# A change to a kernel

A Trainium2 kernel in raw Bass. Each change is traced through the code before it is run; then its result is given, and at the end why.

## The inputs

From the reference program:

~~~python
D_MODEL = 1024
BATCH = 1
SEQ = 1024
DEPTH = 2
GRID_W = 64
EPS = 1e-6
A_HEADS = 8
A_HEAD_DIM = D_MODEL // 16
A_WIDTH = A_HEADS * A_HEAD_DIM
CONV_WIDTH = 3
B_GROUPS = 4
B_GROUP_DIM = D_MODEL // 8
B_WIDTH = B_GROUPS * B_GROUP_DIM
EVEN_IN = 4 * A_WIDTH + 2 * B_WIDTH
EVEN_MIX = A_WIDTH + B_WIDTH
HEAD_DIM = 128
N_HEADS = D_MODEL // HEAD_DIM
N_KV_HEADS = N_HEADS // 4
Q_WIDTH = N_HEADS * HEAD_DIM
KV_WIDTH = N_KV_HEADS * HEAD_DIM
ODD_IN = 2 * Q_WIDTH + 2 * KV_WIDTH
ROPE_THETA = 10000.0
Q_BLOCK = 128
N_EVEN = (DEPTH + 1) // 2
N_ODD = DEPTH // 2
DEPTH_2 = 1
D_MIX = 2 * D_MODEL
D_POOL = D_MIX // 2
D_MLSTM = D_MIX - D_POOL
POOL_WINDOWS = (2, 4, 8, 16)
N_POOL_GROUPS = len(POOL_WINDOWS)
POOL_GROUP_DIM = D_POOL // N_POOL_GROUPS
N_HEADS_2 = 4
HEAD_DIM_2 = D_MLSTM // N_HEADS_2
QKV_BLOCK = 4
N_QKV_BLOCKS = D_MLSTM // QKV_BLOCK
CONV_WIDTH_2 = 5
CHUNK = 128
N_DIRS = 2
NEG_INF = -1e30
_drawn_inputs = setup_inputs
def setup_inputs(seed=0):
    out = dict(first_inputs(seed))
    for name, value in second_inputs(seed + 1).items():
        if name != "x":
            out[name + "_2"] = value
    return out
def setup_inputs(seed=0):
    import zlib
    import numpy as np
    out = dict(_drawn_inputs(seed))
    spreads = {}
    factors = {'norm_odd': 8.0, 'q_gain': 8.0, 'k_gain': 8.0, 'conv_b_2': 4.996}
    for name, (base, spread) in spreads.items():
        noise = np.random.default_rng([zlib.crc32(name.encode()), seed]).standard_normal(out[name].shape)
        drawn = base * np.exp(spread * noise) if base else spread * noise
        out[name] = __import__('jax').numpy.asarray(drawn.astype(out[name].dtype))
    for name, factor in factors.items():
        out[name] = (out[name] * factor).astype(out[name].dtype)
    return out
~~~

## The kernel

This version passes the check below. Parts that the changes do not touch are left out, as marked.

~~~python
from contextlib import ExitStack
import numpy as np
import concourse.bass as bass
from concourse import mybir
P = 128
S = 1024
D = 1024
KT = D // P
HALF = 512
EPS = 1e-6
F32 = mybir.dt.float32
F32R = mybir.dt.float32r
# ... lines 13 to 21 left out
SCORE_SCALE = float(P) ** -0.5
# ... lines 23 to 70 left out
    half, cols = block_slot(block_index(u) + k // QUAD)
# ... lines 72 to 102 left out
    def link(instruction, semaphore=None):
        semaphore = step if semaphore is None else semaphore
        instruction.then_inc(semaphore, 1)
        count[id(semaphore)] = count.get(id(semaphore), 0) + 1
        eng.wait_ge(semaphore, count[id(semaphore)])
# ... lines 108 to 111 left out
def build(nc, x_t, weight_units, channel_params, ident_in, dft_d, dft_s, rope, edge, block_mask,
          qkv_blocks, gate_w, gate_b, pool_w, out):
    ctx = ExitStack()
    with ctx:
# ... lines 116 to 145 left out
        eps_col = keep("eps_col", [P, 1])
        eps2_col = keep("eps2_col", [P, 1])
        ln_ahead = keep("ln_ahead", [P, 1])
# ... lines 149 to 333 left out
        rstd_f = keep("rstd_f", [P, S])
        sq_f = keep("sq_f", [P, 2, S])
        acc_f = keep("acc_f", [P, S])
        pair = [ctx.enter_context(nc.psum_tensor(f"pair{i}", [P, S], F32)) for i in range(2)]
        aux = ctx.enter_context(nc.psum_tensor("aux", [P, 4 * HALF], F32))
# ... lines 339 to 355 left out
        sq_ready, stat_done, rstd_ready = sem("sq_ready"), sem("stat_done"), sem("rstd_ready")
        acc_ready = sem("acc_ready")
# ... lines 358 to 412 left out
        out_made = sem("out_made")
        pool_out = sem("pool_out")
        factor = aux[:, 3 * HALF:4 * HALF]
# ... lines 416 to 532 left out
        def _(sp):
# ... lines 534 to 620 left out
            sp.wait_ge(rstd_ready, 4)
# ... lines 622 to 771 left out
            sp.dma_start(rstd_f[:, :], r_dram).then_inc(r_loaded, 16)
# ... lines 773 to 797 left out
        def _(pool):
# ... lines 799 to 855 left out
                    src = w_raw[:, (u + 1) % RAW, HALF:S]
                else:
                    pool.wait_ge(w_loaded[u % RAW], 16 * (u // RAW + 1))
                    src = w_raw[:, u % RAW, 0:HALF] if name == "P1" else w_raw[:, u % RAW, HALF:S]
                if at < 4:
                    pool.wait_ge(unit_done, FAST - 1 + half)
                else:
                    pool.wait_ge(product_done, at - 2 if at - RING_STEP in (0, 1, 2) else at - 3)
                pool.tensor_copy(hi, src).then_inc(w_hi_done, 1)
                if name not in SUM_OF:
                    pool.wait_ge(w_hi_done, FAST + at + 1)
                    pool.tensor_tensor(lo, src, hi, ALU.subtract).then_inc(block_made, 1)
            for u in range(2, FAST):
                split(u)
            block(0, "P1")
            for q in range(PAIRS):
                if q >= 1:
                    block(q, "P1")
                    block(q - 1, "P4")
                block(q, "P5")
                block(q, "P6")
                block(q, "P2")
                block(q, "P7")
                block(q, "P3")
            block(PAIRS - 1, "P4")
            def block2(p, name):
                s, i = SECOND[p], ORDER2.index(name)
                half, cols = slot_of(p, name)
                hi, lo = w_hi[:, half, cols], w_lo[:, half, cols]
                if name in LOW_ORDER2:
                    pool.wait_ge(sum_made, 4 * PAIRS + 4 * p + SUM_OF[name] + 1)
                    src = w_sum[:, SUM_OF[name] % 3, :]
                elif name == "P4":
                    pool.wait_ge(w_loaded[(s + 1) % RAW], 16 * ((s + 1) // RAW + 1))
                    src = w_raw[:, (s + 1) % RAW, HALF:S]
                else:
                    pool.wait_ge(w_loaded[s % RAW], 16 * (s // RAW + 1))
                    src = w_raw[:, s % RAW, 0:HALF] if name == "P1" else w_raw[:, s % RAW, HALF:S]
                pool.wait_ge(*block_read[block_index(s) + i - 4])
                pool.tensor_copy(hi, src).then_inc(w_hi_done, 1)
                if name not in LOW_ORDER2:
                    pool.wait_ge(w_hi_done, cast_at(p, name))
                    pool.tensor_tensor(lo, src, hi, ALU.subtract).then_inc(block_made if name == "P1" else w_split, 1)
            for u in range(BASE[1], BASE[5]):
                if u in SECOND:
                    for name in ORDER2:
                        block2(SECOND.index(u), name)
                        if SECOND.index(u) == LAST_MZ and name == "P2":
                            mask(0)
                elif not in_pair(u):
                    split(u)
            for u in range(BASE[5], BASE[5] + 2):
                split(u)
            def scaled(h, n, d):
                c = n if d == 0 else CH - 1 - n
                cols = slice(c * P, (c + 1) * P)
                if n in (1, CH // 2):
                    half = n // (CH // 2)
                    pool.wait_ge(gr_loaded[half], 16 * NDIR * (h + 1))
                if n >= 3:
                    pool.wait_ge(ab_done, sums_before(h, n - 2, d) + 1)
                elif h >= 1:
                    pool.wait_ge(ab_done, sums_before(h - 1, CH - n, d) + 1)
                pool.tensor_tensor(cq[:, n % 2, d, :, :], c_rows[:, 2 * h:2 * h + 2, cols],
                                   g_rep[:, d, cols].unsqueeze(1).broadcast_to([P, 2, P]),
                                   ALU.mult).then_inc(cq_ready, 1)
            pool.wait_ge(m_done, 1)
            for h in range(MH):
                pool.wait_ge(row_in[h], ROW_IN[h])
                if h >= 1 and h + 1 < MH:
                    mask(h + 1)
                for n in range(1, CH):
                    for d in range(NDIR):
                        scaled(h, n, d)
                    if h == 0 and n == 2:
                        mask(1)
            for u in range(BASE[5] + 2, UNITS):
                if u in SECOND:
                    for name in ORDER2:
                        block2(SECOND.index(u), name)
# ... lines 936 to 942 stand in the diff
        def _(pe):
            def unit(u, job, hi, lo, layer, kt0=0, wait_operand=False, first=True, last=True, slots=None, read=None, between=None,
                     beside=None):
                pe.wait_ge(w_split, plain(u + 1))
                if first and job >= 2:
                    pe.wait_ge(pair_free[bank(job)], job // 2)
                for k in range(KT):
                    if wait_operand:
                        pe.wait_ge(op_ready, OP0[layer] + kt0 + k + 1)
                    mm = unit_tile(u, job, hi, lo, k, kt0, first, last, slots)
                    if k == KT - 1:
                        mm.then_inc(unit_done, 1)
                    elif read is not None:
                        mm.then_inc(read, 1)
                    if between is not None and k == KT // 2 - 1:
                        between()
                    if beside is not None:
                        beside(k)
            def unit_tile(u, job, hi, lo, k, kt0=0, first=True, last=True, slots=None):
                acc = space(job)
                khi = slots[kt0 + k] if slots else kt0 + k
                klo = LO_SLOT[kt0 + k] if slots else kt0 + k
                wh = weight_tile(w_hi, u, k)
                wl = weight_tile(w_lo, u, k)
                for n, (w, x, kx) in enumerate(((wh, hi, khi), (wh, lo, klo), (wl, hi, khi))):
                    for half in range(2):
                        cols = slice(half * HALF, (half + 1) * HALF)
                        mm = pe.matmul(acc[:, cols], w, x[:, kx, cols],
                                       start=(first and k == 0 and n == 0),
                                       stop=(last and k == KT - 1 and n == 2))
                return mm
            def high_products(u, k, hi, slot, acc=None, first=True):
                acc = pair[bank(u)] if acc is None else acc
                for w in (w_hi, w_lo):
                    for half in range(2):
                        cols = slice(half * HALF, (half + 1) * HALF)
                        pe.matmul(acc[:, cols], weight_tile(w, u, k), hi[:, slot, cols],
                                  start=(first and k == 0 and w is w_hi), stop=False)
            def low_products(u, k, lo, last, acc=None, kt0=0):
                acc = pair[bank(u)] if acc is None else acc
                for half in range(2):
                    cols = slice(half * HALF, (half + 1) * HALF)
                    mm = pe.matmul(acc[:, cols], weight_tile(w_hi, u, k), lo[:, kt0 + k, cols],
                                   start=False, stop=(last and k == KT - 1))
                return mm
            def first_pair(u, layer, hi, lo, slots=tuple(range(KT)), last=True, free=None, between=None, begun=0,
                           acc=None, ahead=KT // 2):
                pe.wait_ge(w_split, plain(u + 1))
                pe.wait_ge(pair_free[bank(u)], u // 2)
                for k in range(begun, KT):
                    pe.wait_ge(hi_ready, OP0[layer] + k + 1)
                    high_products(u, k, hi, slots[k], acc)
                pe.wait_ge(w_split, plain(u + 2))
                pe.wait_ge(pair_free[bank(u + 1)], (u + 1) // 2)
                if free is not None:
                    free()
                for k in range(ahead):
                    high_products(u + 1, k, hi, slots[k])
                for k in range(KT):
                    pe.wait_ge(op_ready, OP0[layer] + k + 1)
                    mm = low_products(u, k, lo, last, acc)
                mm.then_inc(unit_done, 1)
                if between is not None:
                    between()
                for k in range(ahead, KT):
                    high_products(u + 1, k, hi, slots[k])
                for k in range(KT):
                    mm = low_products(u + 1, k, lo, last)
                mm.then_inc(unit_done, 1)
            def norm_stats(n, acc, o):
                pe.wait_ge(acc_ready, (KT - 1) * (n + 1))
                for half in range(2):
                    cols = slice(half * HALF, (half + 1) * HALF)
                    mm = pe.matmul(o[:, cols], ones[:, :], acc[:, cols], start=True, stop=True)
                mm.then_inc(stat_done, 1)
            def part_sums(made, hi, lo, o):
                pe.wait_ge(part_lo, made)
                for half in range(2):
                    cols = slice(half * HALF, (half + 1) * HALF)
                    pe.matmul(o[:, cols], ones_r[:, :], hi[:, cols], start=True, stop=False)
# ... lines 1023 to 1042 left out
            def last_rows(u, hi, lo):
# ... lines 1044 to 1047 left out
                def first_stats():
                    pe.wait_ge(acc_ready, (KT - 1) * 3 + KT - 2)
                    half_stats(0, acc_f, sq_f[:, (KT - 1) % 2, :], aux[:, 0:S])
                half_products(u, u, 1, hi, lo, KT, True, True, between=first_stats).then_inc(half_done, 1)
                half_products(u + 1, u + 1, 1, hi, lo, KT, True, True).then_inc(half_done, 1)
                pe.wait_ge(acc_ready, (KT - 1) * 3 + KT - 1)
                half_stats(1, acc_f, sq_f[:, (KT - 1) % 2, :], aux[:, 0:S])
# ... lines 1055 to 1081 left out
            def fft_channels(j):
                pe.wait_ge(parts_ready, j + 1)
                if j == 0:
                    pe.wait_ge(tables_in, 48)
                    pe.wait_ge(rstd_ready, 1)
# ... lines 1087 to 1166 left out
            for g in range(KV_HEADS):
# ... lines 1168 to 1172 left out
                if g == 0:
                    pe.wait_ge(rstd_ready, 2)
# ... lines 1175 to 1337 left out
            def gates(t, which):
                if which == 0:
                    if t == 0:
                        pe.wait_ge(rstd_ready, 4)
# ... lines 1342 to 1617 left out
        def _(act):
# ... lines 1619 to 1623 left out
            def square(n, k, x, sq, acc):
                if k >= 3:
                    act.wait_ge(acc_ready, (KT - 1) * n + k - 2)
                link(act.activation(acc[:, :] if k == 0 else sq[:, k % 2, :], x[:, k, :], ACT.Square),
                     sq_ready)
            def gained(k, x, gain, hi):
                link(act.activation(hi[:, k, :], x[:, k, :], ACT.Copy, scale=col(gain, k)), hi_ready)
            def norm_ahead(bias=eps_col):
                link(act.activation(ln_ahead[:, :], bias[:, :], ACT.Ln, bias=bias[:, :]))
            def norm_rstd(count, sums, rstd, bias=eps_col):
                act.wait_ge(stat_done, count)
                link(act.activation(rstd[:, :], sums, ACT.Ln, bias=bias[:, :], scale=1.0 / D))
                link(act.activation(rstd[:, :], rstd[:, :], ACT.Exp, scale=-0.5), rstd_ready)
# ... lines 1637 to 1652 left out
            link(act.activation(ln_ahead[:, :], eps_col[:, :], ACT.Copy))
            act.wait_ge(par_in, 16)
            act.wait_ge(x_first, 16)
            link(act.activation(op_hi[:, 0, 0:HALF], xa[:, 0, 0:HALF], ACT.Copy, scale=col("norm_even", 0)), x_half_hi)
            act.wait_ge(x_loaded[0], 16)
            link(act.activation(op_hi[:, 0, HALF:S], xa[:, 0, HALF:S], ACT.Copy, scale=col("norm_even", 0)), hi_ready)
# ... lines 1659 to 1663 left out
            norm_ahead()
            act.wait_ge(op_ready, QUAD)
            for k in range(QUAD):
                link(act.activation(xa[:, k, HALF:S], xa[:, k, HALF:S], ACT.Copy, scale=col("norm_even", k)), copied)
# ... lines 1668 to 1675 left out
            link(act.activation(cmb_hi[:, 0], cmb_raw[:, 0], ACT.Copy, scale=-1.0), copied)
# ... lines 1677 to 1751 left out
            act.wait_ge(acc_ready, (KT - 1) * 2)
            link(act.activation(sums_a_hi[:, :], acc_a[:, :], ACT.Copy), part_hi)
            norm_ahead()
# ... lines 1755 to 1765 left out
            def head_rstd():
                link(act.activation(rstd_b[:, :], rstd_b[:, :], ACT.Exp, scale=-0.5), qrstd)
            def head_ln(src, cols):
                link(act.activation(rstd_b[:, cols], src, ACT.Ln, bias=eps_col[:, :], scale=1.0 / P))
# ... lines 1770 to 1805 left out
            def exponentials(t):
# ... lines 1807 to 1809 left out
                link(act.activation(prob[:, t % 2, :], aux[:, (t % 2) * S:(t % 2 + 1) * S], ACT.Exp,
                                     bias=stat_b[:, t % 2, 0:1], scale=SCORE_SCALE,
# ... lines 1812 to 1858 left out
            for k in range(KT):
                act.wait_ge(x_done, KT + k + 1)
                link(act.activation(op_hi[:, k, :], xc[:, k, :], ACT.Copy, scale=gain_both[:, k:k + 1]), hi_ready)
                square(2, k, xc, sq_c, acc_c)
            act.wait_ge(acc_ready, (KT - 1) * 3)
            link(act.activation(sums_g_hi[:, :], acc_g[:, :], ACT.Copy), part_hi)
            link(act.activation(sums_c_hi[:, :], acc_c[:, :], ACT.Copy), part_hi)
            norm_ahead(eps2_col)
            act.wait_ge(stat_done, 3)
            link(act.activation(rstd_g[:, :], aux[:, S:2 * S], ACT.Ln, bias=eps2_col[:, :], scale=1.0 / D))
            act.wait_ge(stat_done, 4)
            link(act.activation(rstd_c[:, :], aux[:, 0:S], ACT.Ln, bias=eps_col[:, :], scale=1.0 / D))
            link(act.activation(rstd_g[:, :], rstd_g[:, :], ACT.Exp, scale=-0.5), rstd_ready)
            link(act.activation(rstd_c[:, :], rstd_c[:, :], ACT.Exp, scale=-0.5), rstd_ready)
# ... lines 1873 to 1885 left out
            def block_scaled(rows, k):
# ... lines 1887 to 1889 left out
                link(act.activation(part, part, ACT.Copy, scale=col_k), t_scaled)
# ... lines 1891 to 1927 left out
            link(act.activation(gate_rows[:, :], aux[0:16, 2 * HALF:4 * HALF], ACT.Identity,
                                 bias=gb_sb[:, :]), gate_ready)
# ... lines 1930 to 1948 left out
            link(act.activation(l_in[:, :], l_in[:, :], ACT.Exp, scale=-1.0))
            link(act.activation(l_in[:, :], l_in[:, :], ACT.Ln, bias=ones[0:NDIR * MH * CH, 0:1]), row_act)
# ... lines 1951 to 1975 left out
            def gate_factors():
                act.wait_ge(row_dve, 3)
                for out, src, scale in ((low_tok, m_seq, -1.0), (gr_tok, f_exp, 1.0), (key_tok, i_exp, 1.0)):
                    link(act.activation(out[d0, :], src[d0, :], ACT.Exp, scale=scale))
                    link(act.activation(out[d1, :], src[d1, ::-1], ACT.Exp, scale=scale))
                link(act.activation(dec_tok[:, :], dec_sum[:, :], ACT.Exp))
# ... lines 1982 to 2002 left out
            def weigh_keys(h, m):
# ... lines 2004 to 2009 left out
                link(act.activation(k_w[:, ks // 2 % 2, d, :], k_tok[:, h % 2, c, :], ACT.Copy, scale=g_tok[:, c, r:r + 1]),
                     kw_ready)
            def decayed(h, q):
# ... lines 2013 to 2019 left out
                link(act.activation(bm_b[:, d, cols], bm_b[:, d, cols], ACT.Exp,
                                     bias=g_tok[:, c, r:r + 1]), e_ready)
            def factor_ln(h):
                act.wait_ge(bn_ready, h + 1)
                link(act.activation(rstd_h[:, :], bn2[:, h % 2, :, 1], ACT.Ln, bias=eps_col[:, :]))
            def factor_exp(h):
                link(act.activation(rstd_h[:, :], rstd_h[:, :], ACT.Exp, scale=-0.5), rh_ready)
# ... lines 2027 to 2045 left out
            def norm_step(h, c):
                if c == 0:
                    act.wait_ge(shift_ready, h + 1)
                link(act.activation(h_tok[h][:, c, :], h_tok[h][:, c, :], ACT.Identity,
                                     bias=shift_h[:, c:c + 1], scale=rstd_h[:, c:c + 1]))
                if c == CH - 1:
                    signal(ln_done)
            def out_skip(h, i):
# ... lines 2054 to 2060 left out
                link(act.activation(out_buffer(h)[:, i, :], c_rows[:, n, :], ACT.Copy, scale=col("skip", n)),
# ... lines 2062 to 2073 left out
                                     ACT.Copy), acp_ready)
            weigh_keys(0, 0)
            weigh_keys(0, 1)
            for h in range(MH):
                for m in range(NDIR * CH):
                    kh, km = (h, m + 2) if m + 2 < NDIR * CH else (h + 1, m + 2 - NDIR * CH)
                    if kh < MH and km < NDIR * (CH - 1):
                        weigh_keys(kh, km)
                    sum_copy(h, m)
                    if h + 1 < MH and PREP_FROM <= m < PREP_FROM + PREP:
                        take(h + 1, m - PREP_FROM)
                    if h >= 1 and m == FACTOR_AT[h][0]:
                        factor_ln(h - 1)
                    if h >= 1 and m == FACTOR_AT[h][1]:
                        factor_exp(h - 1)
                    if h >= 1 and m in LN_AT[h]:
                        for c in LN_AT[h][m]:
                            norm_step(h - 1, c)
                    if h >= 1 and m in SKIP_AT[h]:
                        out_skip(h - 1, SKIP_AT[h].index(m))
                    if h == LAST and m in EARLY_HI:
                        y3_hi(EARLY_HI[m])
                    if h + 1 < MH and m in DECAY_AT[h]:
                        for q in range(*DECAY_AT[h][m]):
                            decayed(h + 1, q)
            for k in range(4, KT):
                y3_hi(k)
            for i in range(2):
                out_skip(MH - 1, i)
            link(act.activation(ln_ahead[:, :], eps_col[:, :], ACT.Ln, bias=eps_col[:, :]))
            factor_ln(MH - 1)
            factor_exp(MH - 1)
            for c in range(CH):
                norm_step(MH - 1, c)
            def partial_row(e):
                u = BASE[5] + e
                act.wait_ge(unit_done, plain(u + 1))
                act.wait_ge(op_ready, OP0["y3"] + e + 1)
                link(act.activation(xf[:, e, :], pair[bank(u)][:, :], ACT.Copy), skip_ready)
                signal(pair_free[bank(u)])
            def block3_hi(n, name):
                act.wait_ge(t_summed, T_SUMMED0 + T3 + n + 1)
                for t in range(2):
                    act.wait_ge(y_stored[t], stored("y3", 2 * KT - 2 + t))
                link(act.activation(t3_hi[:, T_SLOT[name]], t3_raw[:, T_SLOT[name]], ACT.Copy), t_hi_made)
            def partial_pair(p):
                e = SECOND[p] - BASE[5]
                act.wait_ge(op_ready, OP0["y3"] + min(e + 2, KT))
                product_copy2(p, "P1", xf[:, e, 0:HALF])
                product_copy2(p, "P5", xf[:, e + 1, HALF:S])
                if p > PAIR3:
                    y3_hi(KT)
                product_copy2(p, "P6", xf[:, e, HALF:S])
            act.wait_ge(h_done, NDIR * CH * MH)
            act.wait_ge(upd_done, NDIR * (CH - 1) * MH)
            partial_row(0)
            partial_row(1)
            block3_hi(0, "P5")
            block3_hi(1, "P7")
            partial_row(2)
            block3_hi(2, "P6")
            block3_hi(3, "P4")
            partial_row(3)
            partial_pair(PAIR3)
            partial_pair(PAIR3 + 1)
            for k in range(KT + 1, 2 * KT):
                y3_hi(k)
            for k in range(KT - 2):
                act.wait_ge(x_done, 2 * KT + k + 1)
                square(3, k, xf, sq_f, acc_f)
            def half_square(k, half):
                cols = slice(half * HALF, (half + 1) * HALF)
                act.wait_ge(x_done, 2 * KT + k + 1 + 2 * half)
                if half == 0:
                    act.wait_ge(acc_ready, (KT - 1) * 3 + k - 2)
                link(act.activation(sq_f[:, k % 2, cols], xf[:, k, cols], ACT.Square), sq_ready)
            for half in range(2):
                cols = slice(half * HALF, (half + 1) * HALF)
                if half == 0:
                    half_square(KT - 2, half)
# ... lines 2154 to 2160 stand in the diff
                            half_square(KT - 2, 1)
# ... lines 2162 to 2170 stand in the diff
            def low_part(lo, full, hi, done):
                link(dve.tensor_tensor(lo, full, hi, ALU.subtract), done)
            def gained_low(k, x, gain, op0, hi, lo):
                dve.wait_ge(hi_ready, op0 + k + 1)
                link(dve.scalar_tensor_tensor(out=lo[:, k, :], in0=x[:, k, :], scalar=gain,
                                              in1=hi[:, k, :], op0=ALU.mult, op1=ALU.subtract), op_ready)
            def low(k, full, op0, hi=None, lo=None):
                dve.wait_ge(hi_ready, op0 + k + 1)
                low_part((op_lo if lo is None else lo)[:, k, :], full,
                         (op_hi if hi is None else hi)[:, k, :], op_ready)
            def accumulate(n, k, sq, acc, weighted=None):
                dve.wait_ge(sq_ready, KT * n + k + 1)
                if weighted is not None:
                    if k == 0:
                        link(dve.tensor_scalar(weighted[:, :], acc[:, :], gain2[:, 0:1], None, ALU.mult))
                    else:
                        link(dve.scalar_tensor_tensor(out=weighted[:, :], in0=sq[:, k % 2, :],
                                                      scalar=gain2[:, k:k + 1], in1=weighted[:, :],
                                                      op0=ALU.mult, op1=ALU.add))
                if k >= 1:
                    link(dve.tensor_tensor(acc[:, :], acc[:, :], sq[:, k % 2, :], ALU.add), acc_ready)
            def free(unit_no):
                signal(pair_free[bank(unit_no)])
            link(dve.memset(ones[:, :], 1.0), ready0)
            link(dve.memset(eps_col[:, :], EPS), ready0)
            link(dve.memset(eps2_col[:, :], EPS * EPS), ready0)
            link(dve.tensor_copy(ones_r[:, :], ones[:, :]))
            link(dve.memset(u_pad[:, 0:1], 0.0))
            link(dve.memset(u_pad[:, S + 1:S + 2], 0.0))
            dve.wait_ge(par_in, 16)
            final = par[:, PARAMS["final_norm"]:PARAMS["final_norm"] + KT]
            link(dve.tensor_tensor(gain2[:, :], final, final, ALU.mult))
            link(dve.tensor_scalar(gain2[:, :], gain2[:, :], EPS, None, ALU.add))
            link(dve.tensor_tensor(gain_both[:, :], final,
                                   par[:, PARAMS["norm_in"]:PARAMS["norm_in"] + KT], ALU.mult))
            for half, (made, done) in enumerate(((x_half_hi, x_half_op), (hi_ready, op_ready))):
                cols = slice(half * HALF, (half + 1) * HALF)
                dve.wait_ge(made, 1)
                link(dve.scalar_tensor_tensor(out=op_lo[:, 0, cols], in0=xa[:, 0, cols], scalar=col("norm_even", 0),
                                              in1=op_hi[:, 0, cols], op0=ALU.mult, op1=ALU.subtract), done)
            for k in range(1, KT):
                gained_low(k, xa, col("norm_even", k), 0, op_hi, op_lo)
            for k in range(KT):
                accumulate(0, k, sq_a, acc_a)
            def gained_sum(out, k, cols, other, op):
                link(dve.scalar_tensor_tensor(out=out, in0=xa[:, k, cols], scalar=col("norm_even", k), in1=other,
                                              op0=ALU.mult, op1=op))
            left, right = slice(0, HALF), slice(HALF, S)
            for k in range(QUAD):
                dve.wait_ge(copied, k + 1)
                gained_sum(cmb_raw[:, 0, k, :], k, left, xa[:, k, right], ALU.subtract)
            signal(cmb_summed)
            for k in range(QUAD):
                gained_sum(cmb_raw[:, 1, k, :], QUAD + k, right, xa[:, k, right], ALU.subtract)
            signal(cmb_summed)
            for k in range(QUAD):
                gained_sum(xa[:, k, right], QUAD + k, right, cmb_raw[:, 0, k, :], ALU.add)
            signal(cmb_summed)
            for k in range(QUAD):
                gained_sum(xa[:, QUAD + k, left], QUAD + k, left, xa[:, k, right], ALU.subtract)
            signal(cmb_summed)
            dve.wait_ge(copied, QUAD + 1)
            link(dve.scalar_tensor_tensor(out=cmb_lo[:, 0], in0=cmb_raw[:, 0], scalar=-1.0, in1=cmb_hi[:, 0],
                                          op0=ALU.mult, op1=ALU.subtract), cmb_low)
            def weight_sum(q, n):
                u = FAST + 2 * q
                e0, e1 = w_raw[:, u % RAW, :], w_raw[:, (u + 1) % RAW, :]
                if n == 0:
                    dve.wait_ge(w_loaded[u % RAW], 16 * (u // RAW + 1))
                    dve.wait_ge(w_loaded[(u + 1) % RAW], 16 * ((u + 1) // RAW + 1))
                    link(dve.tensor_tensor(w_sum[:, 0, :], e1[:, 0:HALF], e1[:, HALF:S], ALU.add), sum_made)
                elif n == 1:
                    link(dve.tensor_tensor(w_sum[:, 1, :], w_sum[:, 0, :], e0[:, 0:HALF], ALU.subtract), sum_made)
                elif n == 2:
                    link(dve.tensor_tensor(w_sum[:, 2, :], e0[:, 0:HALF], e1[:, 0:HALF], ALU.subtract), sum_made)
                else:
                    link(dve.tensor_tensor(w_sum[:, 0, :], e0[:, HALF:S], w_sum[:, 1, :], ALU.subtract), sum_made)
            def sum_low_part(q, name):
                at = place(q, name)
                half, cols = ring(at) // 2, slice(ring(at) % 2 * HALF, (ring(at) % 2 + 1) * HALF)
# ... lines 2251 to 2253 left out
            dve.wait_ge(rstd_ready, 1)
# ... lines 2255 to 2261 left out
            def fold_parts(j):
# ... lines 2263 to 2270 left out
                def combine(dst, a, scale, b, op, done=None):
                    link(dve.scalar_tensor_tensor(out=dst, in0=a, scalar=scale, in1=b, op0=ALU.mult, op1=op), done)
# ... lines 2273 to 2408 left out
            dve.wait_ge(rstd_ready, 2)
# ... lines 2410 to 2482 left out
            def normalise(t):
                dve.wait_ge(exp_done, t + 1)
                link(dve.reciprocal(stat_b[:, t % 2, 3:4], stat_b[:, t % 2, 1:2]))
# ... lines 2486 to 2646 left out
            dve.wait_ge(rstd_ready, 3)
# ... lines 2648 to 2915 left out
            def denominators(h, n):
# ... lines 2917 to 2922 left out
                link(dve.reciprocal(part[:, 1, :], part[:, 0, :]))
# ... lines 2924 to 3032 left out
                pair_sum(PAIR3, n)
            for name in ("P7", "P6", "P4"):
                block3_sum(name)
            block3_low("P5")
            pair_low(PAIR3, "P5")
            block3_low("P6")
            pair_low(PAIR3, "P6")
            block3_low("P7")
            pair_sum(PAIR3, 3)
            block3_low("P4")
            pair_low(PAIR3, "P7")
            pair_low(PAIR3, "P3")
            pair_c11(PAIR3, partial_rows(PAIR3))
            for n in range(2):
                pair_sum(PAIR3 + 1, n)
            pair_c22(PAIR3, partial_rows(PAIR3))
            pair_sum(PAIR3 + 1, 2)
            pair_low(PAIR3 + 1, "P5")
            pair3_first_row(PAIR3)
            pair_low(PAIR3 + 1, "P6")
            pair3_second_row(PAIR3)
            pair_sum(PAIR3 + 1, 3)
            pair_low(PAIR3 + 1, "P7")
            pair_low(PAIR3 + 1, "P3")
            pair_c11(PAIR3 + 1, partial_rows(PAIR3 + 1))
            for k in range(8, 10):
                y_low(k)
            pair_c22(PAIR3 + 1, partial_rows(PAIR3 + 1))
            y_low(10)
            pair3_first_row(PAIR3 + 1)
            y_low(11)
            pair3_second_row(PAIR3 + 1)
            for k in range(12, 16):
                y_low(k)
            dve.wait_ge(r_loaded, 16)
            def residual(k):
                dve.wait_ge(x_loaded[k], 64)
                if k < QUAD:
                    dve.wait_ge(skip_ready, 2 * MH + k + 1)
                link(dve.scalar_tensor_tensor(out=x_row[:, :], in0=x_row[:, :], scalar=col("final_norm", k),
                                       in1=rstd_f[:, :], op0=ALU.mult, op1=ALU.mult))
                link(dve.tensor_tensor(xf[:, k, :], xf[:, k, :], x_row[:, :], ALU.add), shift_ready)
            def whole_sum(k):
                u = BASE[5] + KT + k
                dve.wait_ge(unit_done, plain(u + 1))
                link(dve.tensor_tensor(xf[:, k, :], pair[bank(u)][:, :], xf[:, k, :], ALU.add), x_done)
                signal(pair_free[bank(u)])
            def half_sum(k, half):
                cols = slice(half * HALF, (half + 1) * HALF)
                dve.wait_ge(half_done, 2 * half + k - KT + 3)
                link(dve.tensor_tensor(xf[:, k, cols], pair[bank(BASE[5] + KT + k)][:, cols],
                                       xf[:, k, cols], ALU.add), x_done)
            def half_accumulate(half):
                cols = slice(half * HALF, (half + 1) * HALF)
                dve.wait_ge(sq_ready, KT * 4 - 1 + 2 * half)
                link(dve.tensor_tensor(acc_f[:, cols], acc_f[:, cols], sq_f[:, (KT - 2) % 2, cols], ALU.add), acc_ready)
            RESIDUAL_AT = ((1, 2), (3, 4), (5, 6), (7,), (), ())
            residual(0)
            for k in range(KT - 2):
                if k >= 1:
                    accumulate(3, k - 1, sq_f, acc_f)
                whole_sum(k)
                for n in RESIDUAL_AT[k]:
                    residual(n)
            accumulate(3, KT - 3, sq_f, acc_f)
            half_sum(KT - 2, 0)
            half_accumulate(0)
            half_sum(KT - 1, 0)
            def final(half, k):
                cols = slice(half * HALF, (half + 1) * HALF)
                link(dve.scalar_tensor_tensor(out=xf[:, k, cols], in0=xf[:, k, cols], scalar=col("norm_out", k),
                                       in1=rstd_f[:, cols], op0=ALU.mult, op1=ALU.mult), out_made)
            dve.wait_ge(rstd_ready, 5)
            for k in range(2):
                final(0, k)
            half_sum(KT - 2, 1)
            for k in range(2, KT - 4):
                final(0, k)
            half_accumulate(1)
            half_sum(KT - 1, 1)
# ... lines 3113 to 3118 stand in the diff
                                                  in1=factor, op0=ALU.mult, op1=ALU.mult), out_made)
def _tables():
    f = np.float32
    n = np.arange(P)
    ang = 2 * np.pi * np.outer(n, n) / P
    scale = 1.0 / np.sqrt(S * P)
    c, s = np.cos(ang) * scale, np.sin(ang) * scale
    dft_d = np.stack([np.concatenate([c, s], 1), np.concatenate([-s, c], 1)], 1)
    k = np.arange(S).reshape(P, RADIX).T
    phase = 2 * np.pi * (n[:, None, None] * k[None]) / S
    sign = np.where(np.arange(RADIX) < HALF_SET, -1.0, 1.0)
    dft_s = np.stack([np.cos(phase), sign[None, :, None] * np.sin(phase)], 1)
    pairs = P // 4
    inv = (f(10000.0) ** (-np.arange(pairs, dtype=f) / f(pairs))).astype(f)
    t = np.arange(S)
    row, colm = (t // 64).astype(f), (t % 64).astype(f)
    a = np.concatenate([row[None] * inv[:, None], colm[None] * inv[:, None]], 0).astype(f).astype(np.float64)
    cs, sn = np.cos(a), np.sin(a)
    rope = np.stack([np.concatenate([cs, cs]), np.concatenate([-sn, sn])], 1)
    edge = np.ones((4, 2, PAD))
    for g, w in enumerate(WINDOWS):
        left = (w - 1) // 2
        right = w - 1 - left
        for t_ in range(left):
            edge[g, 0, t_] = w / (t_ + right + 1)
        for j in range(right):
            edge[g, 1, PAD - right + j] = w / (left + 1 + right - 1 - j)
    i = np.arange(P)
    block_mask = (i[:, None] // 4 == np.arange(32)[None]).astype(f)
    return {"ident_in": np.eye(P), "dft_d": dft_d, "dft_s": dft_s, "rope": rope,
            "edge": np.broadcast_to(edge, (P, 4, 2, PAD)), "block_mask": block_mask}
def _units(w, blocks):
    out = []
    for b in blocks:
        cols, k0 = b if isinstance(b, tuple) else (b, 0)
        part = w[k0 * P:(k0 + KT) * P][:, cols]
        out.append(part.reshape(KT, P, P).transpose(1, 0, 2).reshape(P, KT * P))
    return out
def kernel(**inputs):
    import concourse.bacc as _bacc
    from concourse.bass_utils import run_bass_kernel_spmd as _run
    a = {k: np.asarray(v) for k, v in inputs.items()}
    def cols(b):
        return np.arange(b * P, (b + 1) * P)
    pair_order = np.concatenate([np.arange(0, P, 2), np.arange(1, P, 2)])
    units = []
    for j in range(AB):
        units += _units(a["w_in_even"][0], [cols(b) for b in (16 + j, j, 8 + j, 20 + j, 4 + j, 12 + j)])
    made = np.concatenate([cols(b) for j in range(AB) for b in (AB + j, j)])
    units += _units(a["w_out_even"][0][made], [cols(e) for e in range(KT)])
    w = a["w_in_odd"][0]
    for g in range(KV_HEADS):
        units += _units(w, [cols(HEADS + g)[pair_order], cols(HEADS + KV_HEADS + g)])
    for h in range(HEADS):
        units += _units(w, [cols(h)[pair_order], cols(HEADS + 2 * KV_HEADS + h)])
    units += _units(a["w_out_odd"][0], [cols(e) for e in range(KT)])
    w = a["w_in_2"][0]
    units += _units(w, [cols(16 + t) for t in range(KT)])
    for g in range(4):
        units += _units(w, [cols(b) for b in (2 * g, 2 * g + 1, 8 + 2 * g, 9 + 2 * g)])
    units += _units(w, [cols(24 + t) for t in range(KT)])
    units += _units(a["w_out_2"][0], [(cols(e), KT * i) for e, i in Y3_UNITS])
    def by_block(v):
        return v.reshape(-1, P).T
    def taps(v):
        return v.reshape(v.shape[0], -1, P).transpose(2, 1, 0).reshape(P, -1)
    params = {"norm_even": by_block(a["norm_even"][0]), "conv_w": taps(a["conv_w"][0]),
              "norm_odd": by_block(a["norm_odd"][0]), "final_norm": by_block(a["final_norm"]),
              "norm_in": by_block(a["norm_in_g_2"][0]), "norm_out": by_block(a["norm_out_g_2"]),
              "q_gain": np.stack([a["q_gain"][0][pair_order], a["q_gain"][0][np.roll(pair_order, P // 2)]], 1),
              "k_gain": np.stack([a["k_gain"][0][pair_order], a["k_gain"][0][np.roll(pair_order, P // 2)]], 1),
              "pool_scale": by_block(a["pool_scale_2"][0]), "conv_w2": taps(a["conv_w_2"][0]),
              "conv_b2": by_block(a["conv_b_2"][0]), "mh_norm": by_block(a["mh_norm_w_2"][0]),
              "skip": by_block(a["skip_w_2"][0])}
    qkv = np.stack([a[k][0] for k in ("w_q_2", "w_k_2", "w_v_2")]).reshape(3, KT, 32, 4, 4)
    straight = qkv.reshape(3, KT, P, 4).transpose(2, 0, 1, 3)
    turned = qkv.transpose(0, 1, 2, 4, 3).reshape(3, KT, P, 4).transpose(2, 0, 1, 3)
    gw = a["w_gates_2"][0].reshape(NDIR, 3 * KT, P, 2, MH).transpose(2, 1, 3, 0, 4).reshape(P, 3 * KT, 16)
    gb = a["b_gates_2"][0].reshape(NDIR, 2, MH).transpose(1, 0, 2).reshape(16, 1)
    arrays = {"x_t": a["x"][0].T.reshape(KT, P, S), "weight_units": np.stack(units),
# ... lines 3199 to 3209 left out
    return r.results[0]["out"].reshape(D, S).T.reshape(1, S, D)
~~~

## The check

Each version is built for the chip and then run in the instruction-level simulator with its race detector on. The run must end, and the outputs must be finite and agree with the reference within bounds. A version can fail by a data race, a semaphore race, a deadlock, NaN or inf, wrong values, a read of memory that it has not written, or a refusal by the build. The simulator fills memory that was never written with NaN and refuses most reads of bytes that still belong to an earlier tile. The race detector takes semaphore waits and drains, with what follows from them, as order. Queue order serves between TensorE's matmuls and transposes, except in the row-tile case below; on another engine it does not order a compute instruction's write after an earlier compute instruction's read, whatever the distance. It also counts as data races, when nothing orders them, two engines on one PSUM bank and 32-partition quadrant, reads included; two matmuls from different row tiles of one tiling mode into one bank and quadrant; and two Pool instructions in which different Q7 cores both read or both write the same 16 partitions, the cores being counted from each operand's start partition. A wait on an engine's compute instruction covers its earlier compute instructions. Most reads of SBUF or PSUM bytes last written under another tensor's name are refused, padding included.

## Change 1, to the kernel above

~~~diff
--- before.py
+++ after.py
@@ -936,7 +936,7 @@
                 elif not in_pair(u):
                     split(u)
             pool.wait_ge(copied, LAST_COPY)
-            pool.wait_ge(rstd_ready, 7)
+            pool.wait_ge(acc_ready, (KT - 1) * 3 + KT)
             for k in POOL_LAST:
                 pool.tensor_tensor(xf[:, k, HALF:S], xf[:, k, HALF:S], rstd_f[:, HALF:S], ALU.mult).then_inc(pool_out, 1)
         @block.tensor
@@ -2154,7 +2154,7 @@
                     half_square(KT - 1, half)
                     norm_ahead()
                     norm_rstd(5, aux[:, cols], rstd_f[:, cols])
-                    norm_ahead()
+                    link(act.activation(ln_ahead[:, :], eps_col[:, :], ACT.Sqrt, bias=eps_col[:, :]))
                     for k in POOL_LAST:
                         link(act.activation(xf[:, k, HALF:S], xf[:, k, HALF:S], ACT.Copy, scale=col("norm_out", k)), copied)
                         if k == POOL_LAST[0]:
@@ -2162,9 +2162,8 @@
                 else:
                     half_square(KT - 1, half)
                     act.wait_ge(stat_done, 6)
-                    link(act.activation(sq_f[:, 0, cols], aux[:, cols], ACT.Ln, bias=eps_col[:, :], scale=1.0 / D))
-                    link(act.activation(factor, sq_f[:, 0, cols], ACT.Exp, scale=-0.5), rstd_ready)
-                    link(act.activation(rstd_f[:, cols], sq_f[:, 0, cols], ACT.Exp, scale=-0.5), rstd_ready)
+                    link(act.activation(rstd_f[:, cols], aux[:, cols], ACT.Sqrt, bias=eps_col[:, :], scale=1.0 / D),
+                         rstd_ready)
         @block.vector
         def _(dve):
             link, signal = linker(dve, dve_step)
@@ -3113,6 +3112,8 @@
             for k in range(KT - 4, KT):
                 final(0, k)
             dve.wait_ge(rstd_ready, 6)
+            link(dve.reciprocal(factor, rstd_f[:, HALF:S]))
+            link(dve.reciprocal(rstd_f[:, HALF:S], rstd_f[:, HALF:S]), acc_ready)
             for k in range(KT):
                 if k not in POOL_LAST:
                     link(dve.scalar_tensor_tensor(out=xf[:, k, HALF:S], in0=xf[:, k, HALF:S], scalar=col("norm_out", k),
~~~

### Trace

1. Hunks in order.
 - Pool: the wait before the POOL_LAST products moves from `rstd_ready` 7 to `acc_ready`, (KT-1)*3+KT = 29.
 - ACT, half 0: the `norm_ahead()` after `norm_rstd(5, ...)` becomes a Sqrt into `ln_ahead`.
 - ACT, half 1: one Ln into `sq_f[:, 0, cols]` and two Exps (`factor`, `rstd_f`) become one Sqrt from `aux[:, cols]` into `rstd_f[:, cols]`, with one `rstd_ready` increment.
 - DVE, after `rstd_ready` 6: a reciprocal from `rstd_f[:, HALF:S]` into `factor` (PSUM, aux columns 1536 to 2047), then one in place on `rstd_f`, incrementing `acc_ready`.

2. Does 29 mean the second reciprocal? `accumulate` links `acc_ready` only for k >= 1: 7 per norm, so 21 after n = 0, 1, 2. That agrees with ACT's `act.wait_ge(acc_ready, (KT - 1) * 3)`. For n = 3, k = 1..5 gives 22 to 26 and `half_accumulate(0)` gives 27, which PE awaits as (KT-1)*3+KT-2. `half_accumulate(1)` gives 28, PE's next wait. The reciprocal makes 29. All increments come from DVE's linker, so its own wait is also for 29. Earlier waiters need 28 or less and are met by the same increments as before.

3. `rstd_ready`: the first two norms give 1 and 2, `rstd_g` and `rstd_c` give 3 and 4, and `norm_rstd(5, ...)` gives 5. Its Ln uses the plain step semaphore and only its Exp uses `rstd_ready`. The new Sqrt gives 6, DVE's wait. Formerly 6 was the `factor` Exp and 7 the `rstd_f` Exp. The printed waits on this semaphore are for 1, 2, 3, 4, 5 and 6, and the one 7 is replaced. No stranded wait.

4. Is there a cycle? The Sqrt needs `stat_done` 6; PE needs `acc_ready` 28 and the squares. DVE does `half_accumulate(1)`, `half_sum(KT - 1, 1)` and the last `final(0, k)` before waiting for 6. None of these needs the Sqrt. ACT's POOL_LAST copies precede its half-1 part and do not need Pool's products. Pool waits on ACT's `copied` and then DVE's 29. The chain is PE, ACT, DVE, Pool, with no printed edge back.

5. Can the Sqrt overwrite `rstd_f[:, 512:1024]` while something reads it? The DMA of `r_dram` was awaited by DVE's `r_loaded`. The last reader is `residual(7)`, issued after `whole_sum(3)` and waited for by its link. ACT's half squares wait for later `x_done` values, such as 2*KT+7+2 for k = 6, half 1. The half-0 `final` reads only columns 0 to 511. Closed.

6. Can DVE's reciprocal pair race on itself? The first has a plain link, so DVE waits for its completion before the second writes the bytes that it read. The second waits for `acc_ready` 29 before the scaling loop. The Trainium skill's VectorE page says that its DRAIN does not make read-after-write safe, but these semaphore waits do.

7. `factor` occupies aux bank 3, now written by DVE. Could PE or ACT still touch that bank? DVE's wait for `rstd_ready` 6 follows ACT's wait for `stat_done` 6, covering earlier PE and ACT work. The last statistics and the Sqrt use `aux[:, 0:S]`, banks 0 and 1. No later PE instruction into bank 3 is printed. The reciprocal has fp32 input in SBUF and fp32 output in PSUM, which the PSUM page allows VectorE. `factor` is then read by the same queue after the link.

8. Pool reads `rstd_f[:, HALF:S]`, which is SBUF and legal for it. A read before the in-place reciprocal would yield a standard deviation rather than its inverse. The wait for 29 excludes that, since 28 is reached earlier. `copied` orders the xf operand. DVE reads `factor`, not `rstd_f`, in its last loop, and skips POOL_LAST.

9. Values: Ln(x/D+eps) then Exp(-0.5·) equals 1/sqrt(x/D+eps). Sqrt with `scale=1.0 / D`, `bias=eps_col` and a reciprocal gives the same. The argument is at least 1e-6, so no division by zero. The ScalarE page measures Sqrt at up to 58 ULP on [1,2), better than Exp's 165, despite the loose budget; it advises precisely a reciprocal with a Sqrt instead of Rsqrt.

10. The early Sqrt into `ln_ahead` takes eps+eps, finite, with `eps_col` written long ago. It only moves the table load; later Copy and Square are filler functions, and the build puts needed loads in. `sq_f[:, 0, HALF:S]` loses its Ln value, whose readers were the two removed Exps. Half 0 still uses its own Ln and Exp before the Sqrt. Shapes are [128, 512] throughout, with no new allocation.

11. No fault found. The riskiest new access is Pool's read of `rstd_f` beside the in-place reciprocal; `pool.wait_ge(acc_ready, (KT - 1) * 3 + KT)` closes it at exactly 29. Forecast: the version passes.

Verdict before the run: it passes the check (chance of passing: 93 in 100).

### Result

The version passed the check. It also gave the right result on a Trainium2 chip.

## Why change 1 passed

A near version failed with a data race:

~~~text
PsumBankConflict: PSUM bank conflict (core 0): Activation READ(aux) and the earlier DVE READ(aux) both use PSUM bank 7, partitions 0-31, and nothing orders them: the earlier instruction is DVE instruction #1553 and engine Activation is only synchronized with DVE instructions through #1552.
[cut]
~~~

From that version to this one:

~~~diff
--- before.py
+++ after.py
@@ -937,5 +937,5 @@
                     split(u)
             pool.wait_ge(copied, LAST_COPY)
-            pool.wait_ge(rstd_ready, 7)
+            pool.wait_ge(acc_ready, (KT - 1) * 3 + KT)
             for k in POOL_LAST:
                 pool.tensor_tensor(xf[:, k, HALF:S], xf[:, k, HALF:S], rstd_f[:, HALF:S], ALU.mult).then_inc(pool_out, 1)
@@ -2165,6 +2165,4 @@
                     link(act.activation(rstd_f[:, cols], aux[:, cols], ACT.Sqrt, bias=eps_col[:, :], scale=1.0 / D),
                          rstd_ready)
-                    act.wait_ge(acc_ready, (KT - 1) * 3 + KT)
-                    link(act.activation(rstd_f[:, cols], factor, ACT.Copy), rstd_ready)
         @block.vector
         def _(dve):
@@ -3115,5 +3113,6 @@
                 final(0, k)
             dve.wait_ge(rstd_ready, 6)
-            link(dve.reciprocal(factor, rstd_f[:, HALF:S]), acc_ready)
+            link(dve.reciprocal(factor, rstd_f[:, HALF:S]))
+            link(dve.reciprocal(rstd_f[:, HALF:S], rstd_f[:, HALF:S]), acc_ready)
             for k in range(KT):
                 if k not in POOL_LAST:
~~~

The place most easily broken is `factor`, the last bank of `aux`. `pair` takes 2 + 2 banks and `aux` four, so `factor` is bank 7. DVE writes it with `dve.reciprocal(factor, ...)` and then reads it as `in1=factor` in its closing products.

In the near version ACT waited for `acc_ready` 29, the increment of that reciprocal, and then read the same bank in `act.activation(rstd_f[:, cols], factor, ACT.Copy)`. Nothing ordered this read with DVE's product reads. The message says that ACT is synchronized through #1552 (likely the reciprocal) and names DVE #1553 (likely the first product).

Two reads count: the check states it, and the PSUM page measures ScalarE-read beside VectorE-read on one bank and quadrant as a collision on trn2. The near version was not run on a chip.

Here `link(dve.reciprocal(rstd_f[:, HALF:S], rstd_f[:, HALF:S]), acc_ready)` makes the second copy from SBUF on DVE, so no ACT access to `factor` follows. The preceding plain `link` makes DVE wait before overwriting its source. Pool's wait is now for `acc_ready`: 21 + 5 + 2 + 1 = 29, given only by the in-place reciprocal, so Pool reads the inverse. This version passed the check and was right on the chip.

The trace in hindsight. The forecast was right. Steps 2, 6, 7 and 8 decide it: the count of 29, the waits between the reciprocals, the bank of `factor`, and Pool's read.

Step 9, "advises precisely a reciprocal with a Sqrt": the page puts the reciprocal first and the `Sqrt` after; the code does the opposite order, equal in mathematics.

Step 10, "Shapes are [128, 512] throughout": `ln_ahead` and `eps_col` are `[P, 1]`. Its "Copy and Square are filler functions" is only half supported, since the page's named fillers do not include Square.

Steps 3 and 7 rested on printed lines only, with parts left out; the pass settles for the checker that no unseen wait or bank access breaks them, and the chip result shows the values hold.

To carry over. When a factor in PSUM is needed in a second place, check which engines read its bank once it is ready: two engines only reading one bank and quadrant still need an order. When a wait is retargeted, recount that its value is first reached by the last write of the bytes read.
